# A change to a kernel

A Trainium2 kernel in raw Bass. Each change is traced through the code before it is run; then its result is given, and at the end why.

## The inputs

From the reference program:

~~~python
D_MODEL = 1024
BATCH = 1
SEQ = 512
DEPTH = 1
HEAD_DIM = 64
N_HEADS_SB = 8
N_HEADS_DSA = 8
N_HEADS_IDX = 8
D_IDX = 64
TOPK_MAX = 256
D_FF = 2816
Q_BLOCK = 128
N_MOD = 9
RMS_EPS = 1e-6
W_SB = N_HEADS_SB * HEAD_DIM
W_DSA = N_HEADS_DSA * HEAD_DIM
IN_SIZES = (W_SB, W_SB, W_SB,
            W_DSA, HEAD_DIM, HEAD_DIM,
            N_HEADS_IDX * D_IDX, D_IDX,
            N_HEADS_IDX)
D_IN = int(sum(IN_SIZES))
SPLIT_POINTS = tuple(int(v) for v in np.cumsum(IN_SIZES)[:-1])
kernel_name = "hybrid_stickbreaking_dsa_macaron_block"
_drawn_inputs = setup_inputs
def setup_inputs(seed: int = 0) -> dict:
    key = jax.random.key(seed)
    ks = jax.random.split(key, 24)
    f32 = jnp.float32
    def dense(k, shape, fan_in, mult=1.0):
        return jax.random.normal(k, shape, f32) * (mult * fan_in ** -0.5)
    def gain(k, shape):
        return 1.0 + 0.05 * jax.random.normal(k, shape, f32)
    L, D = DEPTH, D_MODEL
    return {
        "x": jax.random.normal(ks[0], (BATCH, SEQ, D), f32),
        "c": jax.random.normal(ks[1], (BATCH, D), f32),
        "w_ada": dense(ks[2], (L, D, N_MOD * D), D, 0.5),
        "b_ada": 0.02 * jax.random.normal(ks[3], (L, N_MOD * D), f32),
        "g_ffn1": gain(ks[4], (L, D)),
        "w1_ffn1": dense(ks[5], (L, D, D_FF), D),
        "w3_ffn1": dense(ks[6], (L, D, D_FF), D),
        "w2_ffn1": dense(ks[7], (L, D_FF, D), D_FF),
        "g_mix": gain(ks[8], (L, D)),
        "w_in": dense(ks[9], (L, D, D_IN), D),
        "g_q_dsa": gain(ks[10], (L, HEAD_DIM)),
        "g_k_dsa": gain(ks[11], (L, HEAD_DIM)),
        "w_proj_sb": dense(ks[12], (L, W_SB, D), W_SB),
        "w_proj_dsa": dense(ks[13], (L, W_DSA, D), W_DSA),
        "w_gate": dense(ks[14], (L, D, 2 * D), D),
        "b_gate": 0.02 * jax.random.normal(ks[15], (L, 2 * D), f32),
        "w_out": dense(ks[16], (L, D, D), D),
        "g_ffn2": gain(ks[17], (L, D)),
        "w1_ffn2": dense(ks[18], (L, D, D_FF), D),
        "w3_ffn2": dense(ks[19], (L, D, D_FF), D),
        "w2_ffn2": dense(ks[20], (L, D_FF, D), D_FF),
    }
def setup_inputs(seed=0):
    import zlib
    import numpy as np
    out = dict(_drawn_inputs(seed))
    spreads = {}
    factors = {'g_ffn1': 5.166,
     'g_mix': 2.901,
     'g_q_dsa': 8.0,
     'g_k_dsa': 8.0,
     'b_gate': 34.906,
     'g_ffn2': 7.79}
    for name, (base, spread) in spreads.items():
        noise = np.random.default_rng([zlib.crc32(name.encode()), seed]).standard_normal(out[name].shape)
        drawn = base * np.exp(spread * noise) if base else spread * noise
        out[name] = __import__('jax').numpy.asarray(drawn.astype(out[name].dtype))
    for name, factor in factors.items():
        out[name] = (out[name] * factor).astype(out[name].dtype)
    return out
~~~

## The kernel

This version passes the check below. Parts that the changes do not touch are left out, as marked.

~~~python
from contextlib import ExitStack
import concourse.bass as bass
from concourse import mybir
F32 = mybir.dt.float32
F32R = mybir.dt.float32r
BF16 = mybir.dt.bfloat16
ACT = mybir.ActivationFunctionType
ALU = mybir.AluOpType
AX = mybir.AxisListType
P = 128
D = 1024
S = 512
KD = D // P
NB = S // P
F = 2816
KF = F // P
HD = 64
NH = 8
TOPK = 128
EPS = 1e-6
UP_PAIRS = KF // 2
FFN_UNITS = 3 * UP_PAIRS
SLOT = 2112
# ... lines 24 to 27 left out
XC = HD + HD + HD + NH
U_X = FFN_UNITS
U_QD = U_X + 1
# ... lines 31 to 34 left out
U_GATE = U_VSB + 2
U_PROJ = U_GATE + 8
U_OUT = U_PROJ + 4
U_FFN2 = U_OUT + 4
U_END = U_FFN2 + FFN_UNITS
C_BADA, C_G, C_BGATE, C_C, C_GQ, C_GK, C_END = 0, 72, 96, 112, 120, 121, 122
HEAD_COLS = 2 * D
GROUPS = (9 * D - HEAD_COLS) // 512
LOOP_GROUPS = UP_PAIRS
REST = GROUPS - LOOP_GROUPS
SHIFT_MACS = 7
# ... lines 46 to 52 stand in the diff
S_OFF = {1: 0, 2: 256, 3: 640}
R_OFF = {0: 0, 1: 128, 2: 384, 3: 768}
ROUNDS = TOPK // 8
HALVES = ((slice(0, HD), slice(HD, P)), (slice(HD, P), slice(0, HD)))
# ... lines 57 to 63 stand in the diff
def tile_at(u, t):
    return before(u) + t + 1
def layer_kernel(nc, x, c, w_ada, b_ada, g_ffn1, w1_ffn1, w3_ffn1, w2_ffn1, g_mix, w_in, g_q_dsa, g_k_dsa,
                 w_proj_sb, w_proj_dsa, w_gate, b_gate, w_out, g_ffn2, w1_ffn2, w3_ffn2, w2_ffn2, out):
    ctx = ExitStack()
    with ctx:
# ... lines 70 to 83 left out
        n_hi = sb("n_hi", [P, KD, S], F32R)
        n_at = place[0]
        n_lo = sb("n_lo", [P, KD, S], F32R)
        nx = sb("nx", [P, KD, S], at=n_at)
        raw = [sb(f"raw{i}", [P, SLOT]) for i in range(2)]
        w_hi = [sb(f"w_hi{i}", [P, SLOT], F32R) for i in range(2)]
        w_lo = [sb(f"w_lo{i}", [P, SLOT], F32R) for i in range(2)]
# ... lines 91 to 98 left out
        share = sb("share", [P, P])
        rows = sb("rows", [C_END, P])
        cols = sb("cols", [P, C_END])
        mod = sb("mod", [P, 9 * KD])
        nscale = sb("nscale", [P, 3, KD])
        half_gate = sb("half_gate", [P, 2, KD])
        sc = sb("sc", [P, KD])
        eps = sb("eps", [P, 1])
# ... lines 107 to 119 left out
        nt = sb("nt", [P, 2, S])
        ssq = sb("ssq", [P, S])
# ... lines 122 to 124 left out
        mid_hi = sb("mid_hi", [P, KF, S], F32R)
        mid_lo = sb("mid_lo", [P, KF, S], F32R)
# ... lines 127 to 167 left out
        ps = ctx.enter_context(nc.psum_tensor("ps", [P, 8, S], F32))
# ... lines 169 to 186 left out
        mod_done = sem("mod_done")
        coef = sem("coef")
        raw_in = [sem(f"raw_in{i}") for i in range(2)]
        hi_done, lo_done = sem("hi_done"), sem("lo_done")
        tiles = sem("tiles")
        silu_done, mul_done = sem("silu_done"), sem("mul_done")
        mid_hi_done, mid_lo_done = sem("mid_hi_done"), sem("mid_lo_done")
        h_done = sem("h_done")
        sq_done, ssq_done = sem("sq_done"), sem("ssq_done")
        sum_done, std_done, rstd_done = sem("sum_done"), sem("std_done"), sem("rstd_done")
        nx_done, n_hi_done, n_lo_done = sem("nx_done"), sem("n_hi_done"), sem("n_lo_done")
# ... lines 198 to 219 left out
        gy_done, gz_done, mg_done, mg_hi_done, mg_lo_done = (
            sem(v) for v in ("gy_done", "gz_done", "mg_done", "mg_hi_done", "mg_lo_done"))
        h_t, out_copy = sem("h_t"), sem("out_copy")
        out_in = [sem(f"out_in{i}") for i in range(4)]
        def cols_unit(w, c0, n=256):
            return w[:, c0:c0 + n].rearrange("(k p) n -> p k n", p=P)
        def rows_unit(w, r0, c0, n):
            k = 2048 // n
            return w[r0:r0 + k * P, c0:c0 + n].rearrange("(k p) n -> p k n", p=P)
# ... lines 229 to 231 left out
        def middle_unit(u):
# ... lines 233 to 236 left out
            if u < U_KSB:
                return cols_unit(win, Q_SB + 256 * (u - U_QSB))
            if u < U_VSB:
                return cols_unit(win, K_SB + 256 * (u - U_KSB))
            if u < U_GATE:
                return rows_unit(win, 4 * P * (u - U_VSB), V_SB, 512)
            if u < U_PROJ:
                return cols_unit(wg, 256 * (u - U_GATE))
# ... lines 245 to 255 stand in the diff
            return KD * XC if u == U_X else 2048
        def in_parts(u):
            return 16 * 4 if u == U_X else 16
        def arrived(u):
            extra = in_parts(U_X) - 16 if u % 2 == U_X % 2 and u >= U_X else 0
# ... lines 261 to 263 left out
        def _(sp):
            def load(u, src, n):
                if u >= 2:
                    sp.wait_ge(lo_done, u - 1)
# ... lines 268 to 275 left out
            def ffn(f):
                w1, w3, w2 = ffn_w[f]
                u0 = (0, U_FFN2)[f]
# ... lines 279 to 287 left out
                with sp.Fori(1, UP_PAIRS) as i:
                    sp.wait_ge(lo_done, i * 2 + (u0 - 1))
                    sp.dma_start(raw_as(u0, 256), w1v[bass.ds(i, 1)].rearrange("a p k n -> (a p) k n")
                                 ).then_inc(raw_in[u0 % 2], 16)
                    sp.wait_ge(lo_done, i * 2 + u0)
                    sp.dma_start(raw_as(u0 + 1, 256), w3v[bass.ds(i, 1)].rearrange("a p k n -> (a p) k n")
                                 ).then_inc(raw_in[(u0 + 1) % 2], 16)
                w2v = w2.rearrange("(t k p) n -> t p k n", p=P, k=2)
                u1 = u0 + 2 * UP_PAIRS
                load(u1, w2v[0], 1024)
                with sp.Fori(0, (UP_PAIRS - 1) // 2) as i:
                    for r in range(2):
                        sp.wait_ge(lo_done, i * 2 + (u1 + r))
                        sp.dma_start(raw_as(u1 + 1 + r, 1024),
                                     w2v[bass.ds(i * 2 + (1 + r), 1)].rearrange("a p k n -> (a p) k n")
                                     ).then_inc(raw_in[(u1 + 1 + r) % 2], 16)
            ffn(0)
            sp.wait_ge(lo_done, U_X - 1)
            xr = raw[U_X % 2][:, 0:KD * XC].rearrange("p (k n) -> p k n", n=XC)
            for at, c0, c1 in ((0, K_D, K_D + HD), (HD, V_D, V_D + HD), (2 * HD, W_I, W_END),
                               (2 * HD + NH, K_I, K_I + HD)):
# ... lines 309 to 315 stand in the diff
                sp.dma_start(out_view[m], outb[:, o % 4]).then_inc(out_in[o % 4], 16)
            for i in range(4):
                sp.wait_ge(out_in[i], 16 * KD // 4)
        @block.gpsimd
        def _(pool):
# ... lines 321 to 327 left out
            g.memset(eps[:], EPS).then_inc(consts, 1)
            g.memset(share[:], 1.0 / D).then_inc(consts, 1)
# ... lines 330 to 343 left out
            def ada_load(gr, n, wait):
                if wait is not None:
# ... lines 346 to 349 left out
            pool.wait_ge(rstd_done, 1)
            for m in range(KD):
                pool.wait_ge(xg_done, m + 1)
                g.tensor_tensor(nx[:, m, :], nx[:, m, :], ssq[:], ALU.mult).then_inc(nx_done, 1)
            pool.wait_ge(shift_in[KD - 1], 16)
            for n in range(4):
                ada_load(0, n, 2 * n - 2 if n >= 2 else None)
# ... lines 357 to 374 stand in the diff
            g.affine_select(out=R[:, 0:P], in_=dist[:, 0:P], compare_op=ALU.is_ge, fill=NEG, base=0,
                            pattern=[[-1, P]], channel_multiplier=1).then_inc(consts, 1)
            for gr in range(LOOP_GROUPS, GROUPS):
                for n in range(4):
                    ada_load(gr, n, 8 * gr + 2 * n - 2)
            for n, i in enumerate((1, 2, 3)):
                pool.wait_ge(score_add, NH * (n + 1))
# ... lines 382 to 388 stand in the diff
            a.preload_act_table(ACT.Silu)
            dma_rows = [(C_G, 8, g_ffn1[0].rearrange("(r q) -> r q", q=P)),
# ... lines 391 to 398 left out
            def hi(u):
                act.wait_ge(raw_in[u % 2], arrived(u))
                if u >= 2:
                    act.wait_ge(tiles, before(u - 1))
                n = size(u)
                a.activation(w_hi[u % 2][:, 0:n], raw[u % 2][:, 0:n], ACT.Copy).then_inc(hi_done, 1)
            def hi_in_loop(i, u, signals):
# ... lines 406 to 425 stand in the diff
                with act.Fori(0, UP_PAIRS) as i:
                    hi_in_loop(i, u0 + 1, 4)
                    for t in range(2):
                        act.wait_ge(tiles, i * 4 + tile_at(u0, t))
                        act.wait_ge(mid_lo_done, i * 2 + (j0 + t + 1))
                        a.activation(nt[:, t, :], ps[:, t, :], ACT.Silu).then_inc(silu_done, 1)
# ... lines 432 to 436 left out
                    for t in range(2):
                        act.wait_ge(mul_done, i * 2 + (j0 + t + 3))
                        a.activation(mid_hi[:, bass.ds(i * 2 + t, 1), :], nt[:, t:t + 1, :], ACT.Copy).then_inc(mid_hi_done, 1)
# ... lines 440 to 444 left out
            a.activation(sc[:], cols[:, C_C:C_C + KD], ACT.Silu).then_inc(silu_c, 1)
            a.preload_act_table(ACT.Sqrt)
            for m in range(KD):
                act.wait_ge(x_t, m + 1)
                a.activation(h[:, m, :], ps[:, X_BANKS[m % 4], :], ACT.Copy).then_inc(h_done, 1)
# ... lines 450 to 456 stand in the diff
                a.activation(nx[:, m, :], h[:, m, :], ACT.Copy, scale=nscale[:, 0, m:m + 1]).then_inc(xg_done, 1)
            act.wait_ge(first_in, 16)
# ... lines 459 to 473 stand in the diff
                a.activation(sqt[:, y * P:(y + 1) * P].rearrange("p (b n) -> p b n", n=HD), src,
                             ACT.Square).then_inc(ksq_done, 1)
            hi(U_QD + 1)
            act.wait_ge(kss_done, 1)
            a.activation(kr[:], kr[:], ACT.Sqrt, bias=eps[:], scale=1.0 / HD).then_inc(kstd_done, 1)
            hi(U_QI)
            for j in range(NB):
                act.wait_ge(tiles, tile_at(U_QD + 1, j))
# ... lines 482 to 485 left out
                a.activation(sqt[:], ps[:, 4 + j, :], ACT.Square).then_inc(qsq_done, 1)
# ... lines 487 to 505 left out
            for t in range(8):
# ... lines 507 to 509 left out
                dst = (qsbT if t < 4 else ksbT)[:, t % 4, :]
# ... lines 511 to 575 left out
            hi(U_PROJ + 2)
            for m in range(KD):
                if m == 4:
                    hi(U_PROJ + 3)
                    hi(U_OUT)
# ... lines 581 to 598 stand in the diff
                if o >= 4:
                    act.wait_ge(out_in[o % 4], 16)
                a.activation(outb[:, o % 4], ps[:, m, :].rearrange("p (j q) -> p j q", q=P), ACT.Copy).then_inc(out_copy, 1)
        @block.vector
        def _(dve):
            v = nc.vector
            def lo(u):
                dve.wait_ge(hi_done, u + 1)
                n = size(u)
                v.tensor_tensor(w_lo[u % 2][:, 0:n], raw[u % 2][:, 0:n], w_hi[u % 2][:, 0:n].bitcast(F32),
                                ALU.subtract).then_inc(lo_done, 1)
            def lo_in_loop(i, u):
# ... lines 611 to 638 stand in the diff
            def ada_group(acc, arrive, mac_at, ks=range(KD)):
                for k in ks:
# ... lines 641 to 645 left out
                    else:
                        dve.wait_ge(ada_mac, mac_at + k)
                        v.scalar_tensor_tensor(out=acc, in0=w, scalar=sc[:, k:k + 1], in1=acc,
                                               op0=ALU.mult, op1=ALU.add).then_inc(ada_mac, 1)
            def ada_copy(bank, n, mm):
                dve.wait_ge(ada_mm, mm)
                v.tensor_copy(mod_rows[0:n, :], ps[0:n, bank, :]).then_inc(ada_rows, 1)
            def ada_columns(bank, n, m0, count):
                dve.wait_ge(ada_t, count)
# ... lines 655 to 664 stand in the diff
                j0 = KF * f
                if f == 0:
                    dve.wait_ge(consts, 14)
                with dve.Fori(0, UP_PAIRS) as i:
                    lo_in_loop(i, u0 + 1)
                    if f == 0:
# ... lines 671 to 675 left out
                        v.tensor_scalar(turns[:], turns[:], -1.0, None, ALU.add).then_inc(now_done, 1)
                    lo_in_loop(i, u0 + 2)
                    if f == 0:
                        ada_group(ada_acc[:], i * 32 + 16, i * 8, range(KD // 2, KD))
                        dve.wait_ge(acc_hi_done, i + 1)
                        v.tensor_tensor(acc_lo[:], ada_acc[:], acc_hi[:].bitcast(F32), ALU.subtract).then_inc(acc_lo_done, 1)
# ... lines 682 to 710 left out
            def head_macs(c0, arrive, ks, n):
                for k in ks:
                    dve.wait_ge(arrive[k], 16)
                    w, acc = slab[:, k, c0:c0 + D], head_acc[:, c0:c0 + D]
                    if k == 0:
                        v.tensor_scalar(acc, w, sc[:, 0:1], None, ALU.mult).then_inc(head_mac, 1)
                    else:
                        dve.wait_ge(head_mac, n + k)
                        v.scalar_tensor_tensor(out=acc, in0=w, scalar=sc[:, k:k + 1], in1=acc,
# ... lines 720 to 726 stand in the diff
            scale_of(0)
            head_macs(0, shift_in, range(SHIFT_MACS), KD)
            dve.wait_ge(first_hi, 1)
            v.tensor_tensor(w_lo[0][:, 0:1024], raw[0][:, 0:1024], w_hi[0][:, 0:1024].bitcast(F32),
                            ALU.subtract).then_inc(first_lo, 1)
            dve.wait_ge(hi_done, 1)
            v.tensor_tensor(w_lo[0][:, 1024:2048], raw[0][:, 1024:2048], w_hi[0][:, 1024:2048].bitcast(F32),
                            ALU.subtract).then_inc(lo_done, 1)
            dve.wait_ge(head_mm, 2)
            v.tensor_tensor(mod[:, 0:8], ps[:, 0, 0:8], cols[:, 0:8], ALU.add).then_inc(mod_done, 1)
            dve.wait_ge(mod_done, 2)
            for m in range(KD):
# ... lines 739 to 749 stand in the diff
            for y in range(2):
                dve.wait_ge(tiles, tile_at(U_X, y))
                dve.wait_ge(ksq_done, 1 + y)
                both = ps[:, 1 + y, 0:2 * XC].rearrange("p (b n) -> p b n", n=XC)
                for dup in range(2):
                    v.tensor_copy(ki[:, 2 * y:2 * y + 2, dup, :], both[:, :, 2 * HD + NH:XC]).then_inc(ki_tok, 1)
# ... lines 756 to 758 left out
            v.tensor_reduce(kr[:], sqt[:, 0:NB * HD].rearrange("p (b n) -> p b n", n=HD), AX.X, ALU.add).then_inc(kss_done, 1)
            dve.wait_ge(kstd_done, 1)
            v.reciprocal(kr[:], kr[:]).then_inc(kr_done, 1)
# ... lines 762 to 943 left out
            def merged(m):
# ... lines 945 to 947 left out
                v.tensor_tensor(g, g, ps[:, 4 + m % 4, :], ALU.mult).then_inc(gz_done, 1)
                dve.wait_ge(gz_done, m + 1)
                dve.wait_ge(gy_done, m + 1)
                v.tensor_tensor(g, g, gates[:, m, :], ALU.add).then_inc(mg_done, 1)
            def merged_lo(m):
                dve.wait_ge(mg_hi_done, m + 1)
                v.tensor_tensor(n_lo[:, m, :], gates[:, 8 + m, :], n_hi[:, m, :].bitcast(F32), ALU.subtract).then_inc(mg_lo_done, 1)
            for half in range(2):
                for m in range(4 * half, 4 * half + 4):
                    gated_sb(m)
                    if m == 1:
                        dve.wait_ge(yd_hi_done, 1)
                        v.tensor_tensor(yd_lo[:], ydT[:], yd_hi[:].bitcast(F32), ALU.subtract).then_inc(yd_lo_done, 1)
                    if m == 4 * half + 3:
                        lo(U_PROJ + 2 if half == 0 else U_OUT)
                for m in range(4 * half, 4 * half + 4):
                    merged(m)
                    if m > 4 * half:
# ... lines 966 to 986 stand in the diff
                return pe.matmul(dst, wlo, xhi, start=False, stop=last, skip_group_check=True)
            def column_tile(u, bank, t, act_hi, act_lo, width=256, nk=KD, step=None):
                for k in range(nk):
                    if step is not None:
                        pe.wait_ge(step[0], step[1] + k)
                    w = slice(k * width + t * P, k * width + (t + 1) * P)
                    ins = mm3(ps[:, bank, :], w_hi[u % 2][:, w], w_lo[u % 2][:, w], act_hi[:, k, :], act_lo[:, k, :],
                              k == 0, k == nk - 1)
                return ins
            def token_tile(u, dst, j, w0, n, width, ks, k0, first, last):
                for k in ks:
                    w = slice((k - k0) * width + w0, (k - k0) * width + w0 + n)
                    tok = slice(j * P, (j + 1) * P)
                    f, l = first and k == ks[0], last and k == ks[-1]
                    pe.matmul(dst, n_hi[:, k, tok], w_hi[u % 2][:, w], start=f, stop=False, skip_group_check=True)
# ... lines 1002 to 1015 stand in the diff
                    ins = pe.transpose(ps[:, bank, t * n:(t + 1) * n], mod_rows[0:n, t * P:(t + 1) * P], ident[0:n, 0:n])
                ins.then_inc(ada_t, 1)
# ... lines 1018 to 1040 stand in the diff
                        pe.matmul(ps[0:LOOP_GROUPS, 7, :], now[:], acc_hi[:], start=False, stop=False,
# ... lines 1042 to 1047 stand in the diff
                        if first and m == 0 and f == 0:
                            ada_turn(7, LOOP_GROUPS, 1)
                        if first and m == 7 and f == 0:
                            pe.wait_ge(mod_done, 3)
                        if first and m == 0:
                            pe.wait_ge(silu_done, j0 + KF + 2)
# ... lines 1054 to 1086 stand in the diff
            pe.wait_ge(consts, 14)
            pe.transpose(ps[:, 0, 0:C_END], rows[:], ident[0:C_END, 0:C_END]).then_inc(rows_t, 1)
            for j in range(NB):
                pe.wait_ge(x_in[j], 16)
            def add_x_square(m):
                pe.wait_ge(sq_done, m + 1)
                pe.matmul(ps[:, 4, :], share[:], nt[:, m % 2, :], start=m == 0, stop=m == KD - 1,
                          skip_group_check=True).then_inc(sum_done if m == KD - 1 else sq_used, 1)
            for m in range(KD):
                if m >= 4:
                    pe.wait_ge(h_done, m - 3)
                    pe.wait_ge(sq_done, m - 3)
# ... lines 1099 to 1105 left out
            for t in range(4):
                pe.matmul(ps[0:LOOP_GROUPS, 7, t * P:(t + 1) * P], zeros[:], ones[:], start=t == 0, stop=False,
                          skip_group_check=True)
# ... lines 1109 to 1114 left out
            for k in list(range(SHIFT_MACS, KD)) + [None]:
# ... lines 1116 to 1119 left out
                for t in range(KD):
                    w, r = ((head_acc[:, t * P:(t + 1) * P], ones[:, 0:1]) if k is None else
                            (slab[:, k, t * P:(t + 1) * P], sc[:, k:k + 1]))
                    ins = pe.matmul(ps[:, 0, t:t + 1], w, r, start=k == SHIFT_MACS and t == 0,
                                    stop=k is None and t == KD - 1, skip_group_check=True)
            ins.then_inc(head_mm, 1)
# ... lines 1126 to 1138 stand in the diff
                for j in range(NB):
                    ins = token_tile(u, ps[:, 4 + j, :], j, 0, 512, 512, range(4 * half, 4 * half + 4), 4 * half,
                                     half == 0, half == 1)
                    if half or j == NB - 1:
                        ins.then_inc(tiles, 1)
# ... lines 1144 to 1250 left out
            for hd in range(NH):
# ... lines 1252 to 1257 left out
                for b in range(NB):
                    ins = pe.matmul(psf[:, BLK[b]:BLK[b] + P], ident_bf[:], strict_bf[:], start=False, stop=False,
                                    skip_group_check=True)
# ... lines 1261 to 1291 left out
                for b in range(NB):
                    ins = pe.matmul(ps[half, B_Y, b * P:S], vsb[:, b, hd * HD:(hd + 1) * HD],
                                    sp_a[:, BLK[b]:BLK[b] + S - b * P], start=b == 0, stop=b == NB - 1,
                                    skip_group_check=True)
                ins.then_inc(pv_done, 1)
            sparse(32)
            for n in range(4):
# ... lines 1299 to 1301 left out
                pe.wait_ge(lo_done, u + 1)
                for t in range(4):
                    if n >= 2:
                        pe.wait_ge((gy_done, gz_done)[n % 2], t + 1)
                    column_tile(u, 4 * (n % 2) + t, t, *((ysb_hi, ysb_lo), (yd_hi, yd_lo))[n % 2], width=512,
                                nk=4, step=(ysb_lo_done, 1) if n == 0 else None).then_inc(tiles, 1)
                    if n == 0 and t == 0:
# ... lines 1309 to 1321 stand in the diff
def kernel(**inputs):
    import numpy as np
    import concourse.bacc as bacc
# ... lines 1325 to 1335 left out
~~~

## The check

Each version is built for the chip and then run in the instruction-level simulator with its race detector on. The run must end, and the outputs must be finite and agree with the reference within bounds. A version can fail by a data race, a semaphore race, a deadlock, NaN or inf, wrong values, a read of memory that it has not written, or a refusal by the build. The simulator fills memory that was never written with NaN and refuses most reads of bytes that still belong to an earlier tile. The race detector takes semaphore waits and drains, with what follows from them, as order. Queue order serves between TensorE's matmuls and transposes, except in the row-tile case below; on another engine it does not order a compute instruction's write after an earlier compute instruction's read, whatever the distance. It also counts as data races, when nothing orders them, two engines on one PSUM bank and 32-partition quadrant, reads included; two matmuls from different row tiles of one tiling mode into one bank and quadrant; and two Pool instructions in which different Q7 cores both read or both write the same 16 partitions, the cores being counted from each operand's start partition. A wait on an engine's compute instruction covers its earlier compute instructions. Most reads of SBUF or PSUM bytes last written under another tensor's name are refused, padding included.

## Change 1, to the kernel above

~~~diff
--- before.py
+++ after.py
@@ -46,7 +46,10 @@
 B_Z, B_Y, B_F, B_LG, B_PT, B_O = 0, 3, 4, 5, 6, 7
 X_BANKS = [2, 3, 5, 6]
 W2_ORDER = [4, 5, 6, 0, 1, 2, 3, 7]
-ORDERS = [list(range(KD)), W2_ORDER, list(range(KD)), W2_ORDER]
+HALF = S // 2
+H_BASE = [0, KD, 3 * KD, 5 * KD]
+N_BASE = [0, KD, 3 * KD]
+ADDED = KD - 3
 BLK = {0: 0, 1: 512, 3: 896, 2: 1024}
 ZW = 1280
 IDX = [(i, h) for i in (1, 2, 3) for h in range(NH)]
@@ -57,7 +60,9 @@
 def tiles_of(u):
     if u < U_X or u >= U_FFN2:
         n = u if u < U_X else u - U_FFN2
-        return 2 if n < 2 * UP_PAIRS else KD if n == FFN_UNITS - 1 else 1
+        return 2 if n < 2 * UP_PAIRS else 1 if n < FFN_UNITS - 1 else 2 * KD if u < U_X else KD
+    if U_OUT <= u:
+        return 2 * KD if u == U_FFN2 - 1 else 1
     return {U_X: 2, U_QD: 1, U_QD + 1: NB, U_VSB: 1, U_VSB + 1: NB}.get(u, 4 if U_PROJ <= u < U_OUT else 2)
 def before(u):
     return 1 + sum(tiles_of(v) for v in range(u))
@@ -245,11 +250,13 @@
             if u < U_OUT:
                 w = (w_proj_sb, w_proj_dsa)[(u - U_PROJ) % 2][0]
                 return rows_unit(w, 0, 512 * ((u - U_PROJ) // 2), 512)
-            return cols_unit(w_out[0], 256 * (u - U_OUT))
+            return rows_unit(w_out[0], 2 * P * (u - U_OUT), 0, D)
         def qi_parts(t):
             return [(2 * t + n, own, other) for n, (own, other) in enumerate(HALVES)]
         def qd2_heads(j, half, n):
             return qd2[j][half].rearrange("p (t two) q -> p two t q", two=2)[:, n]
+        def half_tokens(th):
+            return slice(th * HALF, (th + 1) * HALF)
         def raw_as(u, n):
             return raw[u % 2][:, 0:2048].rearrange("p (k n) -> p k n", n=n)
         def size(u):
@@ -309,7 +316,7 @@
                 sp.dma_start(xr[:, :, at:at + c1 - c0], cols_unit(win, c0, c1 - c0)).then_inc(raw_in[U_X % 2], 16)
             for u in range(U_QD, U_FFN2):
                 load(u, middle_unit(u), 512 if u in range(U_QD, U_QI) or u in range(U_VSB, U_GATE)
-                     or u in range(U_PROJ, U_OUT) else 256)
+                     or u in range(U_PROJ, U_OUT) else D if u >= U_OUT else 256)
             ffn(1)
             for o, m in enumerate(W2_ORDER):
                 sp.wait_ge(out_copy, o + 1)
@@ -357,18 +364,24 @@
             with pool.Fori(1, LOOP_GROUPS) as i:
                 for n in range(4):
                     ada_load(i, n, i * 8 + (2 * n - 2))
-            def add_squares(q):
-                for o in range(1, KD - 2):
-                    pool.wait_ge(sq_done, KD * q + o + 1)
+            def add_squares(q, th):
+                tok = half_tokens(th)
+                for o in range(1, ADDED + 1):
+                    pool.wait_ge(sq_done, N_BASE[q] + th * KD + o + 1)
                     if o >= 2:
-                        pool.wait_ge(ssq_done, (KD - 3) * (q - 1) + o - 1)
-                    g.tensor_tensor(ssq[:], ssq[:], nt[:, o % 2, :], ALU.add).then_inc(ssq_done, 1)
-            add_squares(1)
-            pool.wait_ge(hi_done, U_QD + 1)
-            pool.wait_ge(lo_done, U_QD)
-            g.tensor_tensor(w_lo[U_QD % 2][:, 0:2048], raw[U_QD % 2][:, 0:2048], w_hi[U_QD % 2][:, 0:2048].bitcast(F32),
-                            ALU.subtract).then_inc(lo_done, 1)
-            pool.wait_ge(n_lo_done, 2 * KD)
+                        pool.wait_ge(ssq_done, ADDED * (2 * (q - 1) + th) + o - 1)
+                    g.tensor_tensor(ssq[:, tok], ssq[:, tok], nt[:, o % 2, tok], ALU.add).then_inc(ssq_done, 1)
+            def pool_lo(u):
+                pool.wait_ge(hi_done, u + 1)
+                pool.wait_ge(lo_done, u)
+                n = size(u)
+                g.tensor_tensor(w_lo[u % 2][:, 0:n], raw[u % 2][:, 0:n], w_hi[u % 2][:, 0:n].bitcast(F32),
+                                ALU.subtract).then_inc(lo_done, 1)
+            add_squares(1, 0)
+            pool_lo(U_X)
+            add_squares(1, 1)
+            pool_lo(U_QD)
+            pool.wait_ge(n_lo_done, 3 * KD)
             g.iota(dist[:], pattern=[[1, S]], base=0, channel_multiplier=-1,
                    allow_small_or_imprecise_dtypes=True).then_inc(consts, 1)
             pool.wait_ge(consts, 15)
@@ -382,7 +395,9 @@
                 d = score[:, S_OFF[i] + i * P:S_OFF[i] + (i + 1) * P]
                 g.affine_select(out=d, in_=d, compare_op=ALU.is_ge, fill=NOT_CAUSAL, base=0,
                                 pattern=[[-1, P]], channel_multiplier=1).then_inc(causal, 1)
-            add_squares(2)
+            add_squares(2, 0)
+            pool_lo(U_FFN2)
+            add_squares(2, 1)
         @block.scalar
         def _(act):
             a = nc.scalar
@@ -406,20 +421,43 @@
                 act.wait_ge(raw_in[u % 2], i * 16 + arrived(u))
                 act.wait_ge(tiles, i * signals + before(u - 1))
                 a.activation(w_hi[u % 2][:, 0:2048], raw[u % 2][:, 0:2048], ACT.Copy).then_inc(hi_done, 1)
-            def squares(q, o):
-                act.wait_ge(h_done, KD * q + o + 1)
+            def square(q, th, o):
+                tok = half_tokens(th)
+                act.wait_ge(h_done, H_BASE[q] + th * KD + o + 1)
                 if o >= 3:
-                    act.wait_ge(ssq_done, (KD - 3) * (q - 1) + o - 2)
-                a.activation(ssq[:] if o == 0 else nt[:, o % 2, :], h[:, ORDERS[q][o], :], ACT.Square).then_inc(sq_done, 1)
-            def norm_std(q):
-                act.wait_ge(sum_done, q + 1)
-                a.activation(ssq[:], ps[:, 4, :], ACT.Sqrt, bias=eps[:]).then_inc(std_done, 1)
-            def norm_apply(q):
-                act.wait_ge(mod_done, q + 2)
+                    act.wait_ge(ssq_done, ADDED * (2 * (q - 1) + th) + o - 2)
+                dst = ssq[:, tok] if o == 0 else nt[:, o % 2, tok]
+                a.activation(dst, h[:, W2_ORDER[o], tok], ACT.Square).then_inc(sq_done, 1)
+            def norm_std(count, tok=slice(0, S)):
+                act.wait_ge(sum_done, count)
+                a.activation(ssq[:, tok], ps[:, 4, tok], ACT.Sqrt, bias=eps[:]).then_inc(std_done, 1)
+            def norm_hi(q, m, th=None):
+                if m == 0 and not th:
+                    act.wait_ge(mod_done, q + 2)
+                act.wait_ge(nx_done, N_BASE[q] + KD * (th or 0) + m + 1)
+                tok = slice(0, S) if th is None else half_tokens(th)
+                a.activation(n_hi[:, m, tok], nx[:, m, tok], ACT.Identity,
+                             bias=mod[:, 24 * q + m:24 * q + m + 1]).then_inc(n_hi_done, 1)
+            def norm(q, load_table):
+                for o in range(KD):
+                    square(q, 0, o)
+                for o in range(5):
+                    square(q, 1, o)
+                norm_std(2 * q, half_tokens(0))
+                square(q, 1, 5)
+                norm_hi(q, 0, 0)
+                norm_hi(q, 1, 0)
+                square(q, 1, 6)
+                square(q, 1, 7)
+                norm_hi(q, 2, 0)
+                norm_hi(q, 3, 0)
+                norm_std(2 * q + 1, half_tokens(1))
+                if load_table:
+                    a.preload_act_table(ACT.Silu)
+                for m in range(4, KD):
+                    norm_hi(q, m, 0)
                 for m in range(KD):
-                    act.wait_ge(nx_done, KD * q + m + 1)
-                    a.activation(n_hi[:, m, :], nx[:, m, :], ACT.Identity,
-                                 bias=mod[:, 24 * q + m:24 * q + m + 1]).then_inc(n_hi_done, 1)
+                    norm_hi(q, m, 1)
             def ffn(f):
                 u0 = (0, U_FFN2)[f]
                 j0 = KF * f
@@ -450,7 +488,7 @@
                 if m >= 2:
                     act.wait_ge(sq_used, m - 1)
                 a.activation(nt[:, m % 2, :], ps[:, X_BANKS[m % 4], :], ACT.Square).then_inc(sq_done, 1)
-            norm_std(0)
+            norm_std(1)
             a.preload_act_table(ACT.Silu)
             act.wait_ge(coef, 1)
             for m in range(KD):
@@ -459,15 +497,13 @@
             a.activation(w_hi[0][:, 0:1024], raw[0][:, 0:1024], ACT.Copy).then_inc(first_hi, 1)
             act.wait_ge(raw_in[0], 16)
             a.activation(w_hi[0][:, 1024:2048], raw[0][:, 1024:2048], ACT.Copy).then_inc(hi_done, 1)
-            norm_apply(0)
+            for m in range(KD):
+                norm_hi(0, m)
             ffn(0)
             hi(U_X)
             a.preload_act_table(ACT.Sqrt)
-            for o in range(KD):
-                squares(1, o)
-            norm_std(1)
+            norm(1, False)
             hi(U_QD)
-            norm_apply(1)
             for y in range(2):
                 act.wait_ge(tiles, tile_at(U_X, y))
                 src = ps[:, 1 + y, 0:2 * XC].rearrange("p (b n) -> p b n", n=XC)[:, :, 0:HD]
@@ -581,18 +617,10 @@
                 act.wait_ge(mg_done, m + 1)
                 a.activation(n_hi[:, m, :], gates[:, 8 + m, :], ACT.Copy).then_inc(mg_hi_done, 1)
             a.preload_act_table(ACT.Sqrt)
-            hi(U_OUT + 1)
-            for o in range(KD):
-                if o == 2:
-                    hi(U_OUT + 2)
-                if o == 4:
-                    hi(U_OUT + 3)
-                if o == 6:
-                    hi(U_FFN2)
-                squares(2, o)
-            norm_std(2)
-            a.preload_act_table(ACT.Silu)
-            norm_apply(2)
+            for n in range(1, 4):
+                hi(U_OUT + n)
+            hi(U_FFN2)
+            norm(2, True)
             ffn(1)
             for o, m in enumerate(W2_ORDER):
                 act.wait_ge(h_t, o + 1)
@@ -611,28 +639,46 @@
                 dve.wait_ge(hi_done, i * 2 + (u + 1))
                 v.tensor_tensor(w_lo[u % 2][:, 0:2048], raw[u % 2][:, 0:2048], w_hi[u % 2][:, 0:2048].bitcast(F32),
                                 ALU.subtract).then_inc(lo_done, 1)
-            def norm_rstd(q):
-                dve.wait_ge(std_done, q + 1)
-                v.reciprocal(ssq[:], ssq[:]).then_inc(rstd_done, 1)
-            def norm_x(q, m):
+            def norm_rstd(count, tok=slice(0, S)):
+                dve.wait_ge(std_done, count)
+                v.reciprocal(ssq[:, tok], ssq[:, tok]).then_inc(rstd_done, 1)
+            def norm_x(q, m, th):
+                tok = half_tokens(th)
                 if m == 0:
-                    dve.wait_ge(rstd_done, q + 1)
+                    dve.wait_ge(rstd_done, 2 * q + th)
                     dve.wait_ge(coef, (1, 3, 5)[q])
-                v.scalar_tensor_tensor(out=nx[:, m, :], in0=h[:, m, :], scalar=nscale[:, q, m:m + 1], in1=ssq[:],
+                v.scalar_tensor_tensor(out=nx[:, m, tok], in0=h[:, m, tok], scalar=nscale[:, q, m:m + 1], in1=ssq[:, tok],
                                        op0=ALU.mult, op1=ALU.mult).then_inc(nx_done, 1)
-            def norm_lo(q, m):
-                dve.wait_ge(n_hi_done, KD * q + m + 1)
-                v.scalar_tensor_tensor(out=n_lo[:, m, :], in0=nx[:, m, :], scalar=mod[:, 24 * q + m:24 * q + m + 1],
-                                       in1=n_hi[:, m, :].bitcast(F32), op0=ALU.add, op1=ALU.subtract).then_inc(n_lo_done, 1)
-            def norm_apply(q):
-                norm_x(q, 0)
-                norm_x(q, 1)
-                norm_lo(q, 0)
-                norm_x(q, 2)
-                for m in range(1, KD):
+            def norm_lo(q, m, th=None):
+                dve.wait_ge(n_hi_done, N_BASE[q] + KD * (th or 0) + m + 1)
+                tok = slice(0, S) if th is None else half_tokens(th)
+                v.scalar_tensor_tensor(out=n_lo[:, m, tok], in0=nx[:, m, tok], scalar=mod[:, 24 * q + m:24 * q + m + 1],
+                                       in1=n_hi[:, m, tok].bitcast(F32), op0=ALU.add, op1=ALU.subtract).then_inc(n_lo_done, 1)
+            def norm(q, gate):
+                for o in range(KD):
+                    residual(q, o, gate, 0)
+                for o in range(6):
+                    residual(q, o, gate, 1)
+                norm_rstd(2 * q, half_tokens(0))
+                norm_x(q, 0, 0)
+                norm_x(q, 1, 0)
+                residual(q, 6, gate, 1)
+                residual(q, 7, gate, 1)
+                norm_lo(q, 0, 0)
+                for m in range(1, 4):
+                    norm_x(q, m + 1, 0)
+                    norm_lo(q, m, 0)
+                norm_rstd(2 * q + 1, half_tokens(1))
+                for m in range(4, KD):
+                    if m + 1 < KD:
+                        norm_x(q, m + 1, 0)
+                    norm_lo(q, m, 0)
+                norm_x(q, 0, 1)
+                norm_x(q, 1, 1)
+                for m in range(KD):
                     if m + 2 < KD:
-                        norm_x(q, m + 2)
-                    norm_lo(q, m)
+                        norm_x(q, m + 2, 1)
+                    norm_lo(q, m, 1)
             def scale_of(q):
                 v.scalar_tensor_tensor(out=nscale[:, q, :], in0=mod[:, 24 * q + 8:24 * q + 16], scalar=1.0,
                                        in1=cols[:, C_G + 8 * q:C_G + 8 * q + 8], op0=ALU.add, op1=ALU.mult).then_inc(coef, 1)
@@ -655,10 +701,11 @@
                 v.tensor_tensor(mod[:, m0:m0 + 4 * n].rearrange("p (g t) -> p t g", t=4),
                                 ps[:, bank, 0:4 * n].rearrange("p (t g) -> p t g", g=n),
                                 cols[:, m0:m0 + 4 * n].rearrange("p (g t) -> p t g", t=4), ALU.add).then_inc(mod_done, 1)
-            def residual(q, o, bank, gate):
-                m = ORDERS[q][o]
-                dve.wait_ge(tiles, tile_at((U_X - 1, U_OUT, U_END - 1)[q - 1], o))
-                v.scalar_tensor_tensor(out=h[:, m, :], in0=ps[:, bank, :], scalar=gate[:, m:m + 1], in1=h[:, m, :],
+            def residual(q, o, gate, th=None):
+                m = W2_ORDER[o]
+                tok = slice(0, S) if th is None else half_tokens(th)
+                dve.wait_ge(tiles, tile_at((U_X - 1, U_FFN2 - 1, U_END - 1)[q - 1], KD * (th or 0) + o))
+                v.scalar_tensor_tensor(out=h[:, m, tok], in0=ps[:, m, tok], scalar=gate[:, m:m + 1], in1=h[:, m, tok],
                                        op0=ALU.mult, op1=ALU.add).then_inc(h_done, 1)
             def ffn(f):
                 u0 = (0, U_FFN2)[f]
@@ -720,7 +767,7 @@
                                                op0=ALU.mult, op1=ALU.add).then_inc(head_mac, 1)
             dve.wait_ge(silu_c, 1)
             head_macs(D, scale_in, range(KD), 0)
-            norm_rstd(0)
+            norm_rstd(1)
             dve.wait_ge(head_mm, 1)
             v.tensor_tensor(mod[:, 8:16], ps[:, 1, 8:16], cols[:, 8:16], ALU.add).then_inc(mod_done, 1)
             dve.wait_ge(mod_done, 1)
@@ -739,11 +786,7 @@
                 norm_lo(0, m)
             ffn(0)
             dve.wait_ge(coef, 2)
-            for o in range(KD):
-                residual(1, o, W2_ORDER[o], half_gate[:, 0, :])
-            lo(U_X)
-            norm_rstd(1)
-            norm_apply(1)
+            norm(1, half_gate[:, 0, :])
             def rest_group(g, ks=range(KD)):
                 gr = LOOP_GROUPS + g
                 ada_group(ada_rest[:, g, :], 32 * gr + 16, 8 * gr, ks)
@@ -966,21 +1009,16 @@
                         merged_lo(m - 1)
                 merged_lo(4 * half + 3)
                 lo(U_PROJ + 3 if half == 0 else U_OUT + 1)
-            for o in range(KD):
-                if o == 2:
-                    lo(U_OUT + 2)
-                if o == 4:
-                    lo(U_OUT + 3)
-                if o == 6:
-                    lo(U_FFN2)
-                residual(2, o, o, mod[:, 40:48])
-            norm_rstd(2)
-            norm_apply(2)
+            lo(U_OUT + 2)
+            lo(U_OUT + 3)
+            norm(2, mod[:, 40:48])
+            dve.wait_ge(lo_done, U_FFN2 + 1)
             ffn(1)
             for o in range(KD):
-                residual(3, o, W2_ORDER[o], half_gate[:, 1, :])
+                residual(3, o, half_gate[:, 1, :])
         @block.tensor
         def _(pe):
+            ALL = [slice(0, S)]
             def mm3(dst, whi, wlo, xhi, xlo, first, last):
                 pe.matmul(dst, whi, xhi, start=first, stop=False, skip_group_check=True)
                 pe.matmul(dst, whi, xlo, start=False, stop=False, skip_group_check=True)
@@ -1002,14 +1040,30 @@
                     pe.matmul(dst, n_hi[:, k, tok], w_lo[u % 2][:, w], start=False, stop=False, skip_group_check=True)
                     ins = pe.matmul(dst, n_lo[:, k, tok], w_hi[u % 2][:, w], start=False, stop=l, skip_group_check=True)
                 return ins
-            def norm_sum(q):
-                pe.wait_ge(ssq_done, (KD - 3) * q)
-                pe.wait_ge(h_done, KD * q + ORDERS[q].index(4) + 1)
-                pe.matmul(ps[:, 4, :], share[:], ssq[:], start=True, stop=False)
-                pe.wait_ge(sq_done, KD * (q + 1) - 1)
-                pe.matmul(ps[:, 4, :], share[:], nt[:, KD % 2, :], start=False, stop=False)
-                pe.wait_ge(sq_done, KD * (q + 1))
-                pe.matmul(ps[:, 4, :], share[:], nt[:, (KD - 1) % 2, :], start=False, stop=True).then_inc(sum_done, 1)
+            def norm_sum(q, th):
+                tok = half_tokens(th)
+                pe.wait_ge(ssq_done, ADDED * (2 * (q - 1) + th + 1))
+                if th == 0:
+                    pe.wait_ge(h_done, H_BASE[q] + KD + 1)
+                pe.matmul(ps[:, 4, tok], share[:], ssq[:, tok], start=th == 0, stop=False, skip_group_check=True)
+                pe.wait_ge(sq_done, N_BASE[q] + KD * (th + 1) - 1)
+                pe.matmul(ps[:, 4, tok], share[:], nt[:, KD % 2, tok], start=False, stop=False, skip_group_check=True)
+                pe.wait_ge(sq_done, N_BASE[q] + KD * (th + 1))
+                pe.matmul(ps[:, 4, tok], share[:], nt[:, (KD - 1) % 2, tok], start=False, stop=True,
+                          skip_group_check=True).then_inc(sum_done, 1)
+            def row_tile(u, m, k, k_in, act_hi, act_lo, tok, first, last):
+                w = slice(k * D + m * P, k * D + (m + 1) * P)
+                return mm3(ps[:, m, tok], w_hi[u % 2][:, w], w_lo[u % 2][:, w], act_hi[:, k_in, tok], act_lo[:, k_in, tok],
+                           first, last)
+            def by_halves(u, q, k0, act_hi, act_lo):
+                for th in range(2):
+                    for o, m in enumerate(W2_ORDER):
+                        for k in range(2):
+                            ins = row_tile(u, m, k, k0 + k, act_hi, act_lo, half_tokens(th), False, k == 1)
+                        ins.then_inc(tiles, 1)
+                        if th == 1 and o == 3:
+                            norm_sum(q, 0)
+                norm_sum(q, 1)
             def ada_turn(bank, n, count):
                 pe.wait_ge(ada_rows, count)
                 for t in range(4):
@@ -1018,23 +1072,25 @@
             def ffn(f):
                 u0 = (0, U_FFN2)[f]
                 j0 = KF * f
-                with pe.Fori(0, UP_PAIRS) as i:
-                    for r in range(2):
-                        u = u0 + r
-                        pe.wait_ge(lo_done, i * 2 + (u + 1))
-                        pe.wait_ge((silu_done, mul_done)[r], i * 2 + (j0 + 2))
-                        if r == 0:
-                            for k in range(KD):
-                                pe.wait_ge(n_lo_done, KD * 2 * f + k + 1)
-                                for t in range(2):
-                                    w = slice(k * 256 + t * P, k * 256 + (t + 1) * P)
-                                    ins = mm3(ps[:, t, :], w_hi[u % 2][:, w], w_lo[u % 2][:, w], n_hi[:, k, :],
-                                              n_lo[:, k, :], k == 0, k == KD - 1)
-                                    if k == KD - 1:
-                                        ins.then_inc(tiles, 1)
-                        else:
+                def w1_unit(i, tokens):
+                    pe.wait_ge(lo_done, i * 2 + (u0 + 1))
+                    pe.wait_ge(silu_done, i * 2 + (j0 + 2))
+                    for th, tok in enumerate(tokens):
+                        for k in range(KD):
+                            if tokens is not ALL or f == 0:
+                                pe.wait_ge(n_lo_done, N_BASE[2 * f] + KD * th + k + 1)
                             for t in range(2):
-                                column_tile(u, 2 + t, t, n_hi, n_lo).then_inc(tiles, 1)
+                                w = slice(k * 256 + t * P, k * 256 + (t + 1) * P)
+                                ins = mm3(ps[:, t, tok], w_hi[u0 % 2][:, w], w_lo[u0 % 2][:, w], n_hi[:, k, tok],
+                                          n_lo[:, k, tok], k == 0 and th == 0, k == KD - 1)
+                                if k == KD - 1 and th == len(tokens) - 1:
+                                    ins.then_inc(tiles, 1)
+                def w3_unit(i):
+                    u = u0 + 1
+                    pe.wait_ge(lo_done, i * 2 + (u + 1))
+                    pe.wait_ge(mul_done, i * 2 + (j0 + 2))
+                    for t in range(2):
+                        column_tile(u, 2 + t, t, n_hi, n_lo).then_inc(tiles, 1)
                     if f == 0:
                         pe.wait_ge(acc_lo_done, i + 1)
                         pe.wait_ge(now_done, i * 2 + 2)
@@ -1042,6 +1098,11 @@
                                   skip_group_check=True)
                         pe.matmul(ps[0:LOOP_GROUPS, 7, :], now[:], acc_lo[:], start=False, stop=False,
                                   skip_group_check=True).then_inc(ada_mm, 1)
+                w1_unit(0, ALL if f == 0 else [half_tokens(0), half_tokens(1)])
+                with pe.Fori(0, UP_PAIRS - 1) as i:
+                    w3_unit(i)
+                    w1_unit(i + 1, ALL)
+                w3_unit(UP_PAIRS - 1)
                 u1 = u0 + 2 * UP_PAIRS
                 def down(u, k_at, first=False, last=False):
                     for o, m in enumerate(W2_ORDER):
@@ -1054,33 +1115,32 @@
                         if first and m == 2:
                             pe.wait_ge(mul_done, j0 + KF + 2)
                         for k in range(2):
-                            w = slice(k * D + m * P, k * D + (m + 1) * P)
-                            ins = mm3(ps[:, m, :], w_hi[u % 2][:, w], w_lo[u % 2][:, w], mid_hi[:, k_at(k), :],
-                                      mid_lo[:, k_at(k), :], first and k == 0, last and k == 1)
+                            ins = row_tile(u, m, k, k_at(k), mid_hi, mid_lo, slice(0, S), first and k == 0, last and k == 1)
                         if last or m == W2_ORDER[-1]:
                             ins.then_inc(tiles, 1)
                         if last and f == 1 and o >= 2:
                             out_tile(o - 2)
                 def out_tile(o):
                     m = W2_ORDER[o]
-                    pe.wait_ge(h_done, KD * 3 + o + 1)
+                    pe.wait_ge(h_done, H_BASE[3] + o + 1)
                     for j in range(NB):
                         ins = pe.transpose(ps[:, m, j * P:(j + 1) * P], h[:, m, j * P:(j + 1) * P], ident[:])
                     ins.then_inc(h_t, 1)
                 pe.wait_ge(lo_done, u1 + 1)
                 pe.wait_ge(mid_lo_done, j0 + 2 + 2)
-                down(u1, lambda k: slice(k, k + 1), first=True)
+                down(u1, lambda k: k, first=True)
                 pe.wait_ge(mid_lo_done, j0 + KF + 2)
                 with pe.Fori(0, (UP_PAIRS - 3) // 2) as i:
                     for r in range(2):
                         pe.wait_ge(lo_done, i * 2 + (u1 + 2 + r))
                         down(u1 + 1 + r, lambda k: bass.ds(i * 4 + (2 + 2 * r + k), 1))
-                for n in (UP_PAIRS - 2, UP_PAIRS - 1):
-                    pe.wait_ge(lo_done, u1 + n + 1)
-                    down(u1 + n, lambda k: slice(2 * n + k, 2 * n + k + 1), last=n == UP_PAIRS - 1)
+                pe.wait_ge(lo_done, u1 + UP_PAIRS - 1)
+                down(u1 + UP_PAIRS - 2, lambda k: 2 * UP_PAIRS - 4 + k)
+                pe.wait_ge(lo_done, u1 + UP_PAIRS)
                 if f == 0:
-                    norm_sum(1)
+                    by_halves(u1 + UP_PAIRS - 1, 1, KF - 2, mid_hi, mid_lo)
                 else:
+                    down(u1 + UP_PAIRS - 1, lambda k: KF - 2 + k, last=True)
                     out_tile(KD - 2)
                     out_tile(KD - 1)
             pe.wait_ge(rows_in, 16 * 8)
@@ -1126,13 +1186,13 @@
             ffn(0)
             u = U_X
             pe.wait_ge(lo_done, u + 1)
-            for k in range(KD):
-                pe.wait_ge(n_lo_done, KD + k + 1)
-                for j in range(NB):
-                    ins = token_tile(u, ps[:, 1 + j // 2, (j % 2) * XC:(j % 2 + 1) * XC], j, 0, XC, XC, [k], 0,
-                                     k == 0 and j % 2 == 0, k == KD - 1)
-                    if k == KD - 1 and j % 2:
-                        ins.then_inc(tiles, 1)
+            for th in range(2):
+                for k in range(KD):
+                    pe.wait_ge(n_lo_done, N_BASE[1] + KD * th + k + 1)
+                    for j in (2 * th, 2 * th + 1):
+                        ins = token_tile(u, ps[:, 1 + th, (j % 2) * XC:(j % 2 + 1) * XC], j, 0, XC, XC, [k], 0,
+                                         k == 0 and j % 2 == 0, k == KD - 1)
+                ins.then_inc(tiles, 1)
             for half in range(2):
                 u = U_QD + half
                 pe.wait_ge(lo_done, u + 1)
@@ -1309,13 +1369,20 @@
                         sparse(33)
                     if n == 0 and t == 1:
                         yd_turn(3, 16)
-            for m in range(KD):
-                u = U_OUT + m // 2
+            for n in range(3):
+                u = U_OUT + n
                 pe.wait_ge(lo_done, u + 1)
-                if m == 0:
-                    pe.wait_ge(mg_done, KD)
-                column_tile(u, m, m % 2, n_hi, n_lo, step=(mg_lo_done, 1) if m == 0 else None).then_inc(tiles, 1)
-            norm_sum(2)
+                for m in range(KD):
+                    if n == 0:
+                        pe.wait_ge(gy_done if m < 4 else gz_done, m + 5 if m < 4 else m + 1)
+                    for k in range(2):
+                        if m == 0:
+                            pe.wait_ge(mg_lo_done, 2 * n + k + 1)
+                        ins = row_tile(u, m, k, 2 * n + k, n_hi, n_lo, slice(0, S), n == 0 and k == 0, False)
+                ins.then_inc(tiles, 1)
+            pe.wait_ge(lo_done, U_FFN2)
+            pe.wait_ge(mg_lo_done, KD)
+            by_halves(U_FFN2 - 1, 2, KD - 2, n_hi, n_lo)
             ffn(1)
 _INS = ["x", "c", "w_ada", "b_ada", "g_ffn1", "w1_ffn1", "w3_ffn1", "w2_ffn1", "g_mix", "w_in", "g_q_dsa", "g_k_dsa",
         "w_proj_sb", "w_proj_dsa", "w_gate", "b_gate", "w_out", "g_ffn2", "w1_ffn2", "w3_ffn2", "w2_ffn2"]
~~~

### Trace

1. Hunks in order.
- Constants: `ORDERS` goes; `HALF`=256, `H_BASE`=[0,8,24,40], `N_BASE`=[0,8,24], `ADDED`=5.
- `tiles_of`: unit U_X-1 signals 16; U_OUT..U_OUT+2 signal 1; U_FFN2-1 signals 16.
- `middle_unit` and the SP load: `w_out` by 256-row units, width 1024.
- Pool: `add_squares` per half; `pool_lo` on U_X, U_QD, U_FFN2; `lo_done`, `ssq_done`.
- ACT: `square`, `norm_std`, `norm_hi`, `norm`; reads `ps[:,4,tok]`; `hi(U_QD)` now follows `norm(1)`.
- DVE: `norm`, halved `residual`; `lo(U_X)` and `lo(U_FFN2)` go.
- PE: `norm_sum` per half in bank 4, `row_tile`, `by_halves`, peeled `w1_unit`/`w3_unit`, U_X by halves, new out projection.

2. Counts. U_X=33. `h_done`: 8 initial, 16, 16, so bases 8, 24, 40. `sq_done`, `nx_done`, `n_hi_done`, `n_lo_done`: 8, then 16, so 8, 24. `ssq_done` targets `ADDED*(2*(q-1)+th+1)` = 5, 10, 15, 20. `sum_done`, `std_done`, `rstd_done`: 1, then 2, 3, then 4, 5, matching `2*q+th`. `by_halves` increments `tiles` 16 times, as `tiles_of` says. The increment order on ACT (`norm_hi` 0..7 of half 0, then half 1) and on DVE matches the waits. `rows_unit(..., 0, D)` has k=2, 256 rows, 2048 columns per slot.

3. Is there a wait cycle in `norm(1)`? PE after th=1, o=3 needs `ssq_done` 5, `h_done` 17, `sq_done` 15 and 16: these need tiles up to th=1, o=0, issued already. ACT `square(1,1,4)` needs `h_done` 21, from th=1, o=4, which PE issues after `norm_sum(1,0)`, whose needs ACT met earlier in its queue. It also needs `ssq_done` 7; Pool passes `pool_lo(33)` first, needing `hi_done` 34 (before `norm`) and `lo_done` 33. `norm_hi(1,0,0)` needs `nx_done` 9, after DVE's residuals 0..5 and `std_done` 2. `square(1,1,6)` needs `h_done` 23, issued after `norm_x(1,1,0)`. `norm_std(3)` needs `sum_done` 3, needing `sq_done` 24, issued before it. Every chain resolves; q=2 has the same shape, with `hi(U_FFN2)` needing `before(U_FFN2-1)`, reached before `by_halves`.

4. Do PE writes and DVE reads meet in one bank? `by_halves` writes `ps[:, m, tok]` for th=0 in the order 4,5,6,0,1,2,3,7, then the same banks at columns 256:512 for th=1. `residual(1,o,gate,0)` waits `tile_at(32, o)` and reads `ps[:, m, 0:256]` on all 128 partitions. First trip: `residual(1,0,..,0)` reads bank 4 once tile 0 is signalled. PE goes on through tiles 1..7 and reaches th=1, o=0, writing `ps[:,4,256:512]`. The waits PE passes before it: `pe.wait_ge(lo_done, u1 + UP_PAIRS)` = 33, before the whole call. That increment precedes DVE's `norm`. `row_tile` and `mm3` hold no wait, and `by_halves` has none until `norm_sum(q, 0)` at th=1, o=3.

5. So the DVE read of bank 4, columns 0:256, and the six matmuls into bank 4, columns 256:512, have no semaphore between them in either direction: the DVE read waits only for tile 0, and PE waits for no `h_done`. The bytes are disjoint, yet the Trainium skill, page "PSUM — Partial Sum Buffer", states that two engines on the same bank and quadrant collide even at disjoint columns, and that guarding must be by bank and quadrant. The check counts that as a data race. The same holds for o=1 (bank 5), o=2 (bank 6), o=3 (bank 0). From o=4 (bank 1) on, PE has waited `h_done` 17, which covers all th=0 reads. In the earlier code each bank was finished whole before its tile signal, and bank 4 was rewritten only after the `h_done` wait. The new split opens this conflict on four banks, with no closing line.

6. `norm_sum(q,0)` itself. It waits `h_done` ≥ 17, covering both residual reads of bank 4, then `start=True` clears the bank's written-bits and overwrites columns 0:256. `norm_sum(q,1)` uses `start=False` on columns 256:512, whose bits were cleared after the last th=1 write, so its first matmul overwrites; the PSUM page gives this rule. Values hold.

7. ACT `norm_std(2)` reads `ps[:,4,0:256]` against `norm_sum(1,1)` writes to bank 4. The first write waits `ssq_done` 10, needing `sq_done` 8+8+6=22, which is `square(1,1,5)`, issued after `norm_std(2)`; a wait on an ACT compute instruction covers its earlier compute instructions. Closed by that placement.

8. `nt` and `ssq` reuse. `square(q,th,o)` for o≥3 waits for the add of o-2, the prior reader of `nt[:, o%2, tok]`. o=1 and o=2 write fresh halves; for q=1 their earlier readers sit in the FFN lines, partly left out. `norm_std` overwrites `ssq[:, tok]` after `sum_done`, which covers PE's read. Pool adds touch the other half only.

9. `lo_done` now has two incrementing engines. `pool_lo(33)` waits `lo_done` 33 and `hi_done` 34; `pool_lo(34)` waits 34. For U_FFN2, DVE adds `dve.wait_ge(lo_done, U_FFN2 + 1)` before `ffn(1)`, so the loop's increments follow Pool's. The DVE call for unit 35 is left out; it waits on `hi_done` 36 as `lo` does. `pool_lo(33)` writes `w_lo[1]`, last read by unit 31; `hi(33)` waited `before(32)`, which covers it.

10. Peeled FFN. `w1_unit(0, halves)` sets `start` only at k=0, th=0 per bank 0/1; th=1 finds cleared bits. Banks 0 and 1 were read by residuals (2,3,1) and (2,4,1); `n_lo_done` 25 comes from `norm_lo(2,0,0)`, after all residuals on DVE. U_X bank 1 is covered the same way by `n_lo_done` 9. `w1_unit(i+1)` shifts the counts by 2, as the old loop did.

11. Out projection. Banks 0..3 wait `gy_done` m+5, banks 4..7 wait `gz_done` m+1 (5..8), the last reads of `ps[:, 4 + m % 4]`; `gated_sb` is left out. `mg_lo_done` 2n+k+1 covers `n_hi`/`n_lo` row 2n+k. `by_halves(U_FFN2-1, 2, ...)` repeats the conflict of step 5 later in the run. New operands are SBUF for Pool and float32r or fp32 halves for PE; the dynamic `k_in` in `row_tile` keeps the old three-dimensional form.

12. Weighing. No deadlock or count mismatch turned up, and the values trace correctly. The bank conflict of step 5 lacks ordering on every schedule and is met first at the end of the first FFN: DVE reading bank 4, half 0, against PE writing bank 4, half 1. The forecast is a data race by PSUM bank conflict.

Verdict before the run: it fails with a data race (chance of passing: 12 in 100).

### Result

The version failed with a data race.

~~~text
PsumBankConflict: PSUM bank conflict (core 0): PE WRITE(ps) and the earlier DVE READ(ps) both use PSUM bank 4, partitions 0-31, and nothing orders them: the earlier instruction is DVE instruction #246 and engine PE is only synchronized with DVE instructions through #245.
Prior Instruction I-1652 : DVE TensorScalarPtr wait:S[tiles]>=56 out=[dt.float32@h_49_set+2048:[[4096, 128], [1, 256]]] in=[dt.float32@ps_set+2048:[[4096, 128], [1, 256]], dt.float32@half_gate_72_set+4:[[16, 128], [1, 1]], dt.float32@h_49_set+2048:[[4096, 128], [1, 256]]] op0=AluOpType.mult reverse0=False op1=AluOpType.add reverse1=False apply_transpose=False is_tensor_scalar_addr=False is_scalar_tensor_tensor=True is_tensor_tensor_scan=False negate_second_output=False  update:S[h_done]++1
Current Instruction I-3437 :  PE Matmult out=[dt.float32@ps_set+2304:[[4096, 128], [1, 256]]] in=[dt.float32r@mid_hi_91_set+10496:[[11264, 128], [1, 256]], dt.float32r@w_hi0_55_set+512:[[2112, 128], [1, 128]]] start_tensor_calc=False stop_tensor_calc=False tile_size=(128, 128) tile_position=(0, 0) 
~~~

## Trying a fix

Step 5 found this fault. The PE write at `ps_set+2304` is bank 4's second half; DVE #246 reads `ps_set+2048`, its first half. PE must wait for each first-half residual before writing banks 4, 5, 6 and 0; shared `by_halves` mends both norms.

~~~diff
--- before.py
+++ after.py
@@ -1059,4 +1059,6 @@
                 for th in range(2):
                     for o, m in enumerate(W2_ORDER):
+                        if th == 1 and o < 4:
+                            pe.wait_ge(h_done, H_BASE[q] + o + 1)
                         for k in range(2):
                             ins = row_tile(u, m, k, k0 + k, act_hi, act_lo, half_tokens(th), False, k == 1)
~~~

`h_done` reaches `H_BASE[q] + o + 1` when the first-half residual of position `o` has read its bank, so the second-half write follows it. That residual needs only tiles already signalled, so no wait cycle appears. From `o` equal to 4, `norm_sum(q, 0)` has waited for all first-half reads. The remaining risk is a hidden second fault, such as an unseen `lo_done` increment. Chance of passing: 80 in 100.

The patched version passed the check.

The run confirms that the patch cures the fault for the simulator; the patched version was not run on a chip. The passing run includes the q=2 repeat, through the shared `by_halves`. The added order is not more than needed: four waits for each norm, one on each bank's own first-half read. Given up is PE's overlap with that read within one bank; the split by halves stays.

## Why change 1 failed

The deciding rule comes from the Trainium skill, page "PSUM — Partial Sum Buffer": two engines on one bank and quadrant collide even at disjoint columns. Before the change each bank was complete before its `tiles` signal, and bank 4 was rewritten only after the `h_done` wait in `norm_sum`. A chip would be harmed whenever DVE lags enough for the accesses to overlap: that page gives `PSUM_COLLISION` and wrong read data (not run).

The trace in hindsight. Steps 4 and 5 decided it and hold: they named the pair of accesses and PE's last wait before the run. Step 9's "now" misleads, since Pool already incremented `lo_done` for U_QD in the earlier kernel. Step 8 (earlier readers of `nt`), step 9 (the `lo_done` increment for unit 35) and step 11 (`gated_sb`) rested on left-out lines. The patched version leaves the ACT, Pool and DVE code unchanged and passes, which settles those three doubts for the simulator only. The failing run stopped at q=1, so the q=2 conflict of step 11 was never reported by a run.

To carry over. When a change lets two of TensorE, ScalarE and VectorE use one PSUM bank and quadrant at different points, check that a wait, direct or through other waits, orders each pair of their accesses, reads included. Disjoint columns do not separate the two accesses.
